# A change to a kernel

A Trainium2 kernel in Tile. Each change is traced through the code before it is run; then its result is given, and at the end why.

## The inputs

From the reference program:

~~~python
D_MODEL = 2048
BATCH = 1
SEQ = 256
DEPTH = 2
N_A_LAYERS = DEPTH // 2
N_B_LAYERS = DEPTH - N_A_LAYERS
SSM_EXPAND = 2
D_INNER = SSM_EXPAND * D_MODEL
SSM_HEAD_DIM = 64
SSM_HEADS = D_INNER // SSM_HEAD_DIM
SSM_GROUPS = 8
SSM_HEADS_PER_GROUP = SSM_HEADS // SSM_GROUPS
SSM_STATE = 128
CONV_K = 4
SSD_CHUNK = 256
CONV_DIM = D_INNER + 2 * SSM_GROUPS * SSM_STATE
A_IN_DIM = D_INNER + CONV_DIM + SSM_HEADS
GNORM_GROUPS = SSM_GROUPS
ATT_HEADS = 16
ATT_HEAD_DIM = D_MODEL // ATT_HEADS
ATT_WIDTH = ATT_HEADS * ATT_HEAD_DIM
B_IN_DIM = 2 * ATT_WIDTH
KV_DIM = 2 * ATT_WIDTH
MOBA_BLOCK = 256
MOBA_TOPK = 3
Q_CHUNK = 32
ROPE_THETA = 10000.0
EPS = 1e-5
kernel_name = "yoco_mamba2_moba_hybrid"
_drawn_inputs = setup_inputs
def setup_inputs(seed: int = 0) -> dict:
    key = jax.random.key(seed)
    ks = jax.random.split(key, 20)
    f32 = jnp.float32
    def nrm(k, shape, scale):
        return jax.random.normal(k, shape, f32) * scale
    def gain(k, shape):
        return 1.0 + 0.01 * jax.random.normal(k, shape, f32)
    dt = jnp.exp(jax.random.uniform(ks[5], (N_A_LAYERS, SSM_HEADS), f32)
                 * (math.log(0.1) - math.log(0.001)) + math.log(0.001))
    dt_bias = dt + jnp.log(-jnp.expm1(-dt))
    return {
        "x": jax.random.normal(ks[0], (BATCH, SEQ, D_MODEL), f32),
        "a_norm_g": gain(ks[1], (N_A_LAYERS, D_MODEL)),
        "a_w_in": nrm(ks[2], (N_A_LAYERS, D_MODEL, A_IN_DIM), D_MODEL ** -0.5),
        "a_conv_w": nrm(ks[3], (N_A_LAYERS, CONV_K, CONV_DIM), CONV_K ** -0.5),
        "a_conv_b": nrm(ks[4], (N_A_LAYERS, CONV_DIM), 0.01),
        "a_dt_bias": dt_bias,
        "a_A_log": jnp.log(jax.random.uniform(ks[6], (N_A_LAYERS, SSM_HEADS), f32, 1.0, 16.0)),
        "a_D": 1.0 + 0.1 * jax.random.normal(ks[7], (N_A_LAYERS, SSM_HEADS), f32),
        "a_gnorm_g": gain(ks[8], (N_A_LAYERS, D_INNER)),
        "a_w_out": nrm(ks[9], (N_A_LAYERS, D_INNER, D_MODEL), D_INNER ** -0.5),
        "kv_norm_g": gain(ks[10], (D_MODEL,)),
        "w_kv": nrm(ks[11], (D_MODEL, KV_DIM), D_MODEL ** -0.5),
        "b_norm_g": gain(ks[12], (N_B_LAYERS, D_MODEL)),
        "b_w_in": nrm(ks[13], (N_B_LAYERS, D_MODEL, B_IN_DIM), D_MODEL ** -0.5),
        "b_w_out": nrm(ks[14], (N_B_LAYERS, ATT_WIDTH, D_MODEL), ATT_WIDTH ** -0.5),
        "final_norm_g": gain(ks[15], (D_MODEL,)),
    }
def setup_inputs(seed=0):
    import zlib
    import numpy as np
    out = dict(_drawn_inputs(seed))
    spreads = {}
    factors = {'a_norm_g': 5.022,
     'a_conv_b': 5.757,
     'a_gnorm_g': 7.993,
     'kv_norm_g': 8.0,
     'b_norm_g': 8.0,
     'final_norm_g': 166.176,
     'a_D': 12.813}
    for name, (base, spread) in spreads.items():
        noise = np.random.default_rng([zlib.crc32(name.encode()), seed]).standard_normal(out[name].shape)
        drawn = base * np.exp(spread * noise) if base else spread * noise
        out[name] = __import__('jax').numpy.asarray(drawn.astype(out[name].dtype))
    for name, factor in factors.items():
        out[name] = (out[name] * factor).astype(out[name].dtype)
    return out
~~~

## The kernel

This version passes the check below. Parts that the changes do not touch are left out, as marked.

~~~python
import math
from contextlib import ExitStack
import concourse.bass as bass
import concourse.tile as tile
from concourse import mybir
from concourse._compat import with_exitstack
from concourse.masks import make_identity
F32 = mybir.dt.float32
F32R = mybir.dt.float32r
I32 = mybir.dt.int32
AF = mybir.ActivationFunctionType
OP = mybir.AluOpType
P = 128
L = 256
D = 2048
DI = 4096
CONV = 6144
NIN = 10304
G = 8
NH = 16
NEG = -1.0e30
EPS = 1e-5
RAW_BUFS = 4
HI_BUFS = 5
LOOK = 3
MAIN_BANKS = 4
LAG = 1500.0
MARGIN = 750.0
MARGIN_PE = 3000.0
ORDER = "B0 d0 C0 x0 z0 x1 z1 z3 x2 B1 z2 x3 o0 o1 C1 x4 o2 z4 x5 z5 o3 x6 z6 o10 x7 o11 o12 o21 z7 o23 o13 o22 o20 p0 p1 p2 p3".split()
LOAD = 4700.0
WRITE = 5000.0
READ = 7000.0
CALM = 7000.0
STREAM = "z7"
LULL = 1500.0
CROSS = 180.0
class Slots:
    def __init__(self, pool, sizes, banks=None):
        self.pool, self.banks, self.held = pool, banks, {}
        self.shape = {t: shape for t, (shape, _) in sizes.items()}
        self.idle = {t: list(range(n)) for t, (_, n) in sizes.items()}
    def free(self, tag):
        return len(self.idle[tag])
    def make(self, tag, i):
        return self.pool.tile(self.shape[tag], F32, name=tag, tag=f"{tag}{i}", bufs=1)
    def take(self, tag):
        assert self.idle[tag], tag
        i = self.idle[tag].pop(0)
        t = self.make(tag, i)
        self.held[t.tensor.name, t.offset] = tag, i
        if self.banks is not None:
            self.banks.add(t.tensor.name)
        return t
    def give(self, key):
        tag, i = self.held.pop(key)
        self.idle[tag].append(i)
class Parts(Slots):
    def __init__(self, pool, tag, place, shape, n):
        super().__init__(pool, {tag: (shape, n)})
        self.place, self.n, self.tile = place, n, None
    def make(self, tag, i):
        if self.tile is None:
            rows, *cols = self.shape[tag]
            self.tile = self.pool.tile([rows, self.n, *cols], F32, name=tag, tag=self.place)
        return self.tile[:, i]
class Clock:
    def __init__(self):
        self.writes, self.reads, self.last, self.banks = {}, {}, 0.0, set()
    def part(self, a):
        if a.tensor.name in self.banks:
            return a.tensor.name, 0, 0
        row = a.ap[0][0]
        first = a.offset % row if row else a.offset
        return a.tensor.name, first, first + sum(step * (n - 1) for step, n in a.ap[1:])
    def after(self, log, part, engine):
        name, lo, hi = part
        return max([end + (engine.latency if by is engine else CROSS) for x, y, end, by in log.get(name, ())
                    if x <= hi and y >= lo], default=0.0)
    def put(self, log, part, end, engine):
        name, lo, hi = part
        log[name] = [e for e in log.get(name, ()) if e[0] < lo or e[1] > hi][-7:] + [(lo, hi, end, engine)]
class Paced:
    def __init__(self, clock, engine, cost, latency):
        self.clock, self.engine, self.cost, self.latency, self.ns = clock, engine, cost, latency, 0.0
    def __getattr__(self, name):
        call = getattr(self.engine, name)
        def run(out, *args, **kw):
            c = self.clock
            ins = [c.part(a) for a in (*args, *kw.values()) if isinstance(a, bass.AP)]
            to = c.part(out)
            start = max([self.ns, c.after(c.writes, to, self), c.after(c.reads, to, self)]
                        + [c.after(c.writes, i, self) for i in ins])
            self.ns = c.last = start + self.cost(name, out, args, kw)
            c.put(c.writes, to, self.ns, self)
            for i in ins:
                c.put(c.reads, i, self.ns, self)
            return call(out, *args, **kw)
        return run
class Side:
    def __init__(self, clock, engines):
        self.gens, self.clock, self.engines = [], clock, engines
    def add(self, gen, ready=None):
        self.gens.append([gen, ready, self.clock.last])
    def advance(self, entry):
        gen, ready, _ = entry
        if ready is not None and not ready():
            return 0
        before = [e.ns for e in self.engines]
        at = 0.0
        try:
# ... lines 112 to 114 left out
        except StopIteration:
            self.gens.remove(entry)
        entry[2] = max([entry[2], at] + [e.ns for e, b in zip(self.engines, before) if e.ns > b])
        return 1
    def some(self, most):
        PE = self.engines[0]
        for entry in list(self.gens):
            if most <= 0 or any(e.ns > PE.ns + LAG for e in self.engines):
                return
            if entry[2] <= PE.ns - (MARGIN_PE if getattr(entry[1], "pe", False) else MARGIN):
                most -= self.advance(entry)
    def step(self):
        return sum([self.advance(entry) for entry in list(self.gens)])
@with_exitstack
def trunk_kernel(ctx: ExitStack, tc: tile.TileContext, x, xT, params, heads, a_w_in, a_w_dt, a_w_out, w_kv, b_w_in,
# ... lines 130 to 132 left out
    def is_ap(v):
        return isinstance(v, bass.AP)
    def pe_cost(name, out, args, kw):
        n = math.prod(out.shape[1:])
        if name == "transpose":
            return n / 1.2
        if kw["rhs"].dtype == F32R:
            return n / 2.4 + 13.5
        return 4 * n / 2.4 * (0.56 if out.shape[0] == 64 else 1.02)
    def act_cost(name, out, args, kw):
        fixed = 50.0 if args[0].tensor.name in clock.banks else 93.0
        return math.prod(out.shape[1:]) / 1.2 + fixed + 94.0 * sum(
            is_ap(kw.get(k)) for k in ("scale", "bias", "accum_out"))
    def dve_cost(name, out, args, kw):
        n = max(math.prod(a.shape[1:]) for a in (out, *filter(is_ap, args)))
        scalars = {"tensor_scalar": args[1:3], "scalar_tensor_tensor": args[1:2]}.get(name, ())
        return n / 0.96 + 69.0 + 60.0 * sum(map(is_ap, scalars))
    PE = Paced(clock, nc.tensor, pe_cost, 0.0)
    ACT = Paced(clock, nc.scalar, act_cost, 143.0)
    DVE = Paced(clock, nc.vector, dve_cost, 127.0)
    POOL, SP = nc.gpsimd, nc.sync
    def dram(t, offset, ap):
        return bass.AP(tensor=t.tensor, offset=t.offset + offset, ap=ap)
    const = ctx.enter_context(tc.tile_pool(name="const", bufs=1))
    big = ctx.enter_context(tc.tile_pool(name="big", bufs=1))
    wts = ctx.enter_context(tc.tile_pool(name="wts", bufs=RAW_BUFS))
    hbm = ctx.enter_context(tc.tile_pool(name="hbm", bufs=1, space=bass.MemoryType.DRAM))
    psum = ctx.enter_context(tc.tile_pool(name="psum", bufs=1, space=bass.MemoryType.PSUM))
    scratch = ExitStack()
    work = scratch.enter_context(tc.tile_pool(name="ssd", bufs=2, reuse_waits="tile"))
    S = [Slots(work, {"T": ([P, 512], 2), "u": ([P, 4, L], 1), "xs": ([P, 4, L], 4), "xd": ([P, 2, 512], 1),
# ... lines 164 to 166 left out
    B = {}
    ctx.enter_context(tc.manual_schedule())
    side = Side(clock, [PE, ACT, DVE])
    def of(tag):
        return next(s for s in (banks, S[0], spare) if tag in s.shape)
    def can(*tags):
        def ready():
            return all(of(t).free(t) >= tags.count(t) for t in tags)
        ready.pe = "s" in tags
        return ready
    def take(tag):
        return of(tag).take(tag)
    freed = []
    def give(*tiles):
        for t in tiles:
            key = t.tensor.name, t.offset
            freed.append((next(s for s in (banks, S[0], spare) if key in s.held), key, clock.last))
    def settle(until):
        for f in [f for f in freed if f[2] <= until]:
            f[0].give(f[1])
            freed.remove(f)
    def force(until):
        settle(math.inf)
        hurry[0] = True
        while not until():
            assert side.step(), "side work waits for itself"
            settle(math.inf)
        hurry[0] = False
    def some(most):
        settle(PE.ns - MARGIN)
        side.some(most)
    def copied(t, begin=0.0, issue=700.0):
        copies[0] = max(PE.ns, copies[0], begin) + issue
        clock.put(clock.writes, clock.part(t), copies[0] + READ, POOL)
        return copies[0] + READ
    hurry = [False]
    quiet = [0.0]
    def lull(more=0.0):
        return hurry[0] or PE.ns >= quiet[0] + more
    def begun_now(begin=0.0):
        quiet[0] = max(PE.ns, quiet[0], begin) + LULL
    def make_room(tag):
        force(can(tag))
    blocks = []
    def block(w, n, ks, operand, form, evac, key):
        blocks.append(dict(w=w, n=n, ks=ks, operand=operand, form=form, evac=evac, key=key))
    units = []
    def lay_out():
        for b in blocks:
            ks = b["ks"][::16 if b["form"] == "dt" else 2]
            if b["form"] == "rows":
                units.extend([(b, k, None) for k in ks[:3]] + [(b, k, j) for j in (0, 1) for k in ks[3:]])
            else:
                units.extend((b, k, None) for k in ks)
        def late(first, n, m):
            i = next(i for i, u in enumerate(units) if u[0] is first)
            p, q = units[i:i + n], units[i + n:i + 2 * n]
            units[i:i + 2 * n] = p[:n - m] + q[:n - m] + p[n - m:] + q[n - m:]
        units[:17] = [units[i] for i in (0, 9, 1, 10, *range(2, 8), 11, 12, 13, 8, *range(14, 17))]
        late(blocks[n_out], 4, 2)
        late(blocks[n_fin], 8, 2)
    RAW, HI, LO = {}, {}, {}
    loads, copies, ended = [0.0], [0.0], {}
    def load(u):
        if u >= len(units) or units[u][2] == 1:
            return
        b, k, _ = units[u]
        if b["form"] == "dt":
            t = wts.tile([P, 16, 64], F32, name="raw_dt", tag="raw")
            SP.dma_start(t.rearrange("p k c -> p (k c)"), b["w"])
        else:
            t = RAW.get(u)
            if t is None:
                t = wts.tile([P, 2, 512], F32, name="raw", tag="raw")
                SP.dma_start(t.rearrange("p i c -> p (i c)"), b["w"][b["n"], k // 2])
        RAW[u] = t
        loads[0] = max(loads[0] + 1200.0, DVE.ns)
        clock.put(clock.writes, clock.part(t), loads[0] + LOAD, SP)
    def split(u):
        b, k, j = units[u]
        if j == 1:
            HI[u], LO[u] = HI.pop(("kept", k)), LO.pop(("kept", k))
            return lambda: None
        t = RAW.pop(u)
        if b["form"] == "dt":
            HI[u] = big.tile([P, 16, P], F32R, name="dtp", tag="y6")
            hi, lo = HI[u][:, :, :64], HI[u][:, :, 64:]
        else:
            hi = wts.tile([P, 2, 512], F32R, name="hi", tag="hi", bufs=HI_BUFS)
            lo = wts.tile([P, 2, 512], F32R, name="lo", tag="lo", bufs=HI_BUFS)
            HI[u], LO[u] = hi, lo
        if j == 0:
            HI["kept", k], LO["kept", k] = hi, lo
        ACT.ns = max(ACT.ns, ended.get(u - HI_BUFS, 0.0))
        if not u:
            def part(i):
                if i == 0:
                    DVE.tensor_copy(hi[:, i, :], t[:, i, :])
                else:
                    ACT.activation(hi[:, i, :], t[:, i, :], AF.Copy)
                yield
                DVE.tensor_sub(lo[:, i, :], t[:, i, :], hi[:, i, :].bitcast(F32))
            return part
        ACT.activation(hi, t, AF.Copy)
        return lambda: DVE.tensor_sub(lo, t, hi.bitcast(F32))
    accs, held = {}, []
    def bank(name):
        t = psum.tile([P, 512], F32, name=name, tag="mm", bufs=MAIN_BANKS)
        clock.banks.add(t.tensor.name)
        return t
    def products(u):
        b, k, row = units[u]
        acc = accs.setdefault(id(b), {})
        if b["form"] == "dt":
            ps, w = bank("ps_dt"), HI.pop(u)
            for i in range(16):
                PE.matmul(ps, lhsT=w[:, i, :], rhs=b["operand"](i), start=i == 0, stop=i == 15)
            b["evac"](ps)
            some(4)
            return
        hi, lo, k0, k1 = HI.pop(u), LO.pop(u), b["ks"][0], b["ks"][-1]
        last = k + 1 == k1
        rows = (0, 1) if row is None else (row,)
        if u < 8:
            x = [b["operand"](k + i) for i in range(2)]
            order = (0, 2, 1, 4, 3, 5) if u == 0 else range(6)
            for j in rows:
                if k == k0:
                    acc[j] = bank("ps")
            for n, (low, w, i) in enumerate([(0, hi, 0), (0, hi, 1), (L, hi, 0), (L, hi, 1), (0, lo, 0), (0, lo, 1)][o]
                                            for o in order):
                for j in rows:
                    PE.matmul(acc[j], lhsT=x[i][:, low + j * P:low + (j + 1) * P], rhs=w[:, i, :],
                              start=k == k0 and n == 0, stop=False)
            for _ in range(1 if u < 4 else 2):
                next(prep)
            return
        for j in rows:
            if k == k0:
                acc[j] = bank("ps")
            for i in range(2):
                xo = b["operand"](k + i)
                first, end = k + i == k0, k + i == k1
                xh, xl = xo[:, j * P:(j + 1) * P], xo[:, L + j * P:L + (j + 1) * P]
                PE.matmul(acc[j], lhsT=xh, rhs=hi[:, i, :], start=first, stop=False)
                PE.matmul(acc[j], lhsT=xl, rhs=hi[:, i, :], start=False, stop=False)
                PE.matmul(acc[j], lhsT=xh, rhs=lo[:, i, :], start=False, stop=end)
                if not end:
                    some(2)
            if last and u == 9:
                held.append((acc[j], j))
            elif last:
                b["evac"](acc[j], j)
            if u == 8:
                next(prep)
            some(2)
    turned = [0]
    def turn(ps, t, rows=None):
        if rows is not None:
            ACT.activation(ps, ps, AF.Copy, scale=rows[:, t:t + 1])
        if t == 0:
            make_room("U")
            st["U"] = take("U")
            turned[0] += 1
            st["D"] = hbm.tile([L, 512], F32, name="turned", tag=f"D{turned[0] % 2}")
        make_room("T")
        T, U, D = take("T"), st["U"], st["D"]
        DVE.transpose(T.rearrange("p (q j l) -> p q j l", q=4, j=4), ps.rearrange("p (j q l) -> p q j l", q=4, j=4))
        SP.dma_start(D[t * P:(t + 1) * P, :], T)
        written = DVE.ns + WRITE
        freed.append((S[0], (T.tensor.name, T.offset), written))
        if t:
            for q in range(4):
                src = bass.AP(tensor=D.tensor, offset=D.offset + q * P, ap=[[512, 32], [32 * 512, 8], [1, P]])
                POOL.dma_start(U[32 * q:32 * q + 32].rearrange("p (b c) -> p b c", b=8), src)
            begun_now(written)
            return U, copied(U, written, 4 * 600.0)
        return U, None
    def by_channel(U):
        return U.rearrange("p (b j l) -> p j b l", b=8, j=4)
    def in_32s(a):
        return a.rearrange("p j (b l) -> p j b l", l=32)
    xt = [big.tile([P, 8, L], F32, name=f"xt{t}", tag=f"y{4 + t}") for t in range(2)]
    xv = x[0].rearrange("(t p) d -> p t d", p=P)
    x01 = big.tile([P, 528], F32, name="x01", tag="y1")
    g_a = x01[:, 0:16]
    def load_x(k, n):
        c = 16 + L * k
        to = x01[:, c if k else 0:c + L] if k < 2 else xt[k // 8][:, k % 8:k % 8 + n, :].rearrange("p k l -> p (k l)")
        SP.dma_start(to, xT[:, c if k else 0:c + n * L])
    def x_pair(k):
        return x01[:, 16:] if k == 0 else xt[k // 8][:, k % 8:k % 8 + 2, :].rearrange("p k l -> p (k l)")
    RAW[0] = wts.tile([P, 2, 512], F32, name="raw", tag="raw")
    for i in range(2):
        load_x(i, 1)
        nc.scalar.dma_start(RAW[0][:, i, :], a_w_in[16, 0][:, i * 512:(i + 1) * 512])
    ident = const.tile([P, P], F32, name="ident")
    make_identity(nc, ident)
    par = const.tile([P, 336], F32, name="par")
    dta = const.tile([64, 2], F32, name="dta")
    tri = const.tile([P, 384], F32, name="tri", tag="c0")
    POOL.memset(tri, 1.0)
    for c in (0, 256):
        POOL.affine_select(out=tri[:, c:c + P], in_=tri[:, c:c + P], compare_op=OP.is_ge, fill=0.0, base=0,
                           pattern=[[1, P]], channel_multiplier=-1)
    def rsqrt(t, count, whole=False):
        v, h, y, a = (t[:, i, :] for i in range(4))
        DVE.tensor_scalar(v, v, 1.0 / count, EPS, op0=OP.mult, op1=OP.add)
        if DVE.ns > PE.ns and not whole:
            yield
        DVE.tensor_scalar(y.bitcast(I32), v.bitcast(I32), 1, None, op0=OP.logical_shift_right)
        DVE.tensor_scalar(h, v, -0.5, None, op0=OP.mult)
        if DVE.ns > PE.ns and not whole:
            yield
        DVE.tensor_scalar(y.bitcast(I32), y.bitcast(I32), -1, 0x5F3759DF, op0=OP.mult, op1=OP.add)
        if DVE.ns > PE.ns and not whole:
            yield
        for _ in range(3):
            DVE.tensor_mul(a, y, y)
            if DVE.ns > PE.ns and not whole:
                yield
            DVE.tensor_mul(a, a, h)
            if DVE.ns > PE.ns and not whole:
                yield
            DVE.scalar_tensor_tensor(y, a, 1.5, y, op0=OP.add, op1=OP.mult)
            if DVE.ns > PE.ns and not whole:
                yield
    def root(t, count):
        v, h, y, a = (t[:, i, :] for i in range(4))
        DVE.tensor_scalar(v, v, 1.0 / count, EPS, op0=OP.mult, op1=OP.add)
        ACT.activation(h, v, AF.Sqrt)
        DVE.reciprocal(y, h)
        DVE.tensor_mul(a, y, y)
        DVE.tensor_mul(a, a, v)
        DVE.tensor_scalar(a, a, -0.5, 1.5, op0=OP.mult, op1=OP.add)
        DVE.tensor_mul(y, y, a)
    ones = const.tile([P, 2], F32, name="ones")
    DVE.memset(ones[:, 0:1], 1.0)
    ACT.activation(ones[:, 1:2], ones[:, 0:1], AF.Sqrt)
    ss = const.tile([P, 2, 4], F32, name="ss")
    early = big.tile([P, 2, 1024], F32, name="early", tag="y0")
    DVE.memset(early[:, 0, 512:512 + P], 1.0)
    warm = take("s")
    def warm_up():
        w = early[:, 0, 512:512 + P]
        PE.matmul(warm.rearrange("p (a c) -> p a c", a=4), lhsT=w, rhs=w[:, None, :].to_broadcast([P, 4, P]),
                  start=True, stop=True)
    warm_up()
    warm_up()
    nt = const.tile([P, 4, 2], F32, name="r0")
    r0 = nt[:, 2, :]
    r0h = const.tile([P, 2], F32, name="r0h")
    def squares(h):
        total, s = early[:, 0, :512], early[:, 1, h % 2 * 512:(h % 2 + 1) * 512]
        v = x_pair(2 * h)
        ACT.activation(s if h else total, v, AF.Square)
        if h:
            DVE.tensor_add(total, total, s)
    def first_norm():
        p = take("s")
        for t in range(2):
            for i in range(2):
                PE.matmul(p[:, t:t + 1], lhsT=early[:, 0, i * L + t * P:i * L + (t + 1) * P], rhs=ones[:, 0:1],
                          start=i == 0, stop=i == 1)
        DVE.tensor_copy(nt[:, 0, :], p[:, 0:2])
        give(p)
        root(nt, D)
        DVE.tensor_scalar(r0h, r0, 0.5, None, op0=OP.mult)
    cbias, cw = par[:, 0:48], par[:, 112:304]
    g_gn, g_kv, g_b, Dv = par[:, 48:80], par[:, 80:96], par[:, 96:112], par[:, 304:336]
    negA = const.tile([64, 1], F32, name="negA")
    def parameters():
        ACT.activation(negA, dta[:, 1:2], AF.Exp)
        DVE.tensor_scalar(negA, negA, -1.0, None, op0=OP.mult)
    def operand(dst, v, gain):
        ACT.activation(dst[:, :L], v, AF.Copy, scale=gain)
        DVE.scalar_tensor_tensor(dst[:, L:], v, gain, dst[:, :L].bitcast(F32), op0=OP.mult, op1=OP.subtract)
    def operands(dst, v, n=L):
        ACT.activation(dst[:, :, :n], v, AF.Copy)
        DVE.tensor_sub(dst[:, :, n:], v, dst[:, :, :n].bitcast(F32))
    hT = big.tile([P, 16, 2 * L], F32R, name="hT", tag="op")
# ... lines 448 to 450 left out
    def h_gen():
        for k in range(16):
            operand(hT[:, k, :], x_pair(k // 2 * 2)[:, k % 2 * L:(k % 2 + 1) * L], g_a[:, k:k + 1])
            st["h", k] = True
            yield
    def dt_evac(ps):
        w = big.tile([P, 5, L], F32, name="dtw", tag="y7")
# ... lines 458 to 467 left out
        give(p)
        DVE.tensor_scalar(v, v, dta[:, 0:1], None, op0=OP.add)
        side.add(dt_gen(w))
    def dt_gen(w):
# ... lines 472 to 476 left out
        DVE.tensor_scalar(m, e, 2.0, None, op0=OP.add)
# ... lines 478 to 486 left out
        DVE.scalar_tensor_tensor(m, m, 1.0, s, op0=OP.add, op1=OP.mult)
        DVE.tensor_scalar(e, u, 0.0, None, op0=OP.max)
        dt = s2
        DVE.scalar_tensor_tensor(dt, m, 2.0, e, op0=OP.mult, op1=OP.add)
        yield
        a, b = m, e
        DVE.tensor_scalar(b, dt, negA, None, op0=OP.mult)
# ... lines 494 to 496 left out
        AC = hbm.tile([64, L], F32, name="AC")
# ... lines 498 to 501 left out
        DVE.tensor_copy(b[0:64, :], dt)
        yield DVE.ns + 3000.0
        yield can("s")
        p = take("s")[:, :L].rearrange("p (t c) -> p t c", t=2)
# ... lines 506 to 508 left out
        dal = const.tile([P, 2, P], F32, name="dal", tag="c1")
# ... lines 510 to 512 left out
    def conv_gen(U, there, c, key, group=None):
# ... lines 514 to 531 left out
        DVE.scalar_tensor_tensor(v, u, 1.0, v, op0=OP.add, op1=OP.mult)
# ... lines 533 to 537 left out
        U = u.rearrange("p j l -> p (j l)")
# ... lines 539 to 541 left out
        X = hbm.tile([P, 1024], F32, name="turned_x", tag=f"X{group % 2}")
        SP.dma_start(X, U)
        written = DVE.ns + WRITE
        for b in range(4):
            src = bass.AP(tensor=X.tensor, offset=X.offset + b * L, ap=[[1024, 32], [32 * 1024, 4], [1, L]])
            POOL.dma_start(U[32 * b:32 * b + 32].rearrange("p (a c) -> p a c", a=4), src)
        yield copied(U, written, 4 * 600.0)
        yield lambda: "dal" in st and can("xd")()
        xd = take("xd")
        for t in range(2):
# ... lines 552 to 557 left out
    def conv_evac(c, key, group=None):
        def evac(ps, t):
            U, there = turn(ps, t, r0)
            if t:
                side.add(conv_gen(U, there, c, key, group))
        return evac
    def cb_gen(q):
        B, C = st.pop(("B", q)), st.pop(("C", q))
        yield max(when["B", q], when["C", q])
        for j in range(4):
            yield can("s", "cb")
# ... lines 569 to 576 left out
    def c_evac(q):
        base = conv_evac(40 + 4 * q, ("C", q))
        def evac(ps, t):
            base(ps, t)
            if t:
                side.add(cb_gen(q), lambda: ("B", q) in st and ("C", q) in st)
        return evac
    def em_gen(g, j):
        c = 4 * g + j
        E = take("em")
        AC = st["AC"]
        R = bass.AP(tensor=AC.tensor, offset=AC.offset + 2 * c * L, ap=[[0, P], [L, 2], [1, L]])
# ... lines 589 to 600 left out
        st["em", g, j], when["em", g, j] = E, clock.last
        st["ems", g] = st.get(("ems", g), 0) + 1
        if st["ems", g] == 4:
            give(st["cb", g])
    def y_gen(g):
        yield lambda: ("xd", g) in st and st.get(("ems", g)) == 4
        yield max(when["xd", g], *(when["em", g, j] for j in range(4)))
        yield can("s", "s")
        xd, y = st["xd", g], st["xs", g]
        Q = []
        for i in (0, 2):
            q = take("s").rearrange("p (j l) -> p j l", j=2)
            Q.append(q)
            for j in (i, i + 1):
                E = st.pop(("em", g, j))
# ... lines 616 to 640 left out
    def norm_gen(g):
        y = st.pop(("y", g))
        if g == 4:
            yield lambda: st.get(("n", 3)) == 4
        if g > 4:
            yield lambda: ("done", "o13" if g == 7 else "o3") in st
        s = big.tile([P, 4, L], F32, name="squares", tag=f"y{g % 5}")
        ACT.activation(s, y, AF.Square)
# ... lines 649 to 661 left out
        R = s[:, 0, :]
# ... lines 663 to 670 left out
        yn[g] = big.tile([P, 4, 2 * L], F32R, name=f"yn{g}", tag=f"y{g % 5}")
# ... lines 672 to 676 left out
    def z_gen(U, there, g):
        yield there
        if g in (1, 3):
            yield lambda: g == 1 or st.get(("n", 1)) == 4
            z = big.tile([P, 1024], F32, name=f"z{g}", tag="y4")
        else:
            yield can("z")
            z = take("z")
        ACT.activation(z, U, AF.Tanh)
        yield
        DVE.scalar_tensor_tensor(z, z, 1.0, U, op0=OP.add, op1=OP.mult)
        give(U)
        st["z", g] = z
    def z_evac(g):
        def evac(ps, t):
            U, there = turn(ps, t, r0h)
            if t:
                side.add(z_gen(U, there, g))
        return evac
    def x_evac(g):
        base = conv_evac(4 * g, ("xs", g), g)
        def evac(ps, t):
            base(ps, t)
            if not t:
                return
            for j in range(4):
                side.add(em_gen(g, j), lambda: "AC" in st and can("em")() and lull())
            side.add(y_gen(g))
            side.add(norm_gen(g), lambda: st.get(("n", g)) == 4)
        return evac
    def h_op(k):
        return hT[:, k, :]
    def open_b():
        force(lambda: not side.gens)
        scratch.close()
        p = scratch.enter_context(tc.tile_pool(name="att", bufs=2, reuse_waits="tile"))
        B["p"] = p
        S[0] = Slots(p, {"T": ([P, 512], 2), "U": ([P, 1024], 3), "q": ([P, 2, L], 2),
                         "Es": ([P, 2, 384], 2), "m": ([P, 16], 2), "PT": ([P, 2, 384], 1)})
        B["x1T"] = [p.tile([P, 8, L], F32, name=f"x1T{i}", tag=f"V{i}", bufs=1) for i in range(2)]
        cs = p.tile([P, 2, L], F32, name="cs", bufs=1)
        POOL.dma_start(cs, rope_cs)
        B["cs"] = cs
        negm = const.tile([P, L], F32, name="negm", tag="c1")
        POOL.memset(negm, 0.0)
        POOL.affine_select(out=negm[:, P:], in_=negm[:, P:], compare_op=OP.is_ge, fill=NEG, base=0,
                           pattern=[[-1, P]], channel_multiplier=1)
        B["negm"] = negm
    def x1_load(t):
        for n in range(4):
            yield lambda: lull(LULL) and ("o", n) in st and can("T")()
            x1, w, c = B["x1"][t], take("T"), slice(n * 512, (n + 1) * 512)
            POOL.dma_start(w, xv[:, t, c])
            begun_now()
            yield copied(w)
            DVE.tensor_add(x1[:, c], x1[:, c], w)
            give(w)
            st["x1", t] = n
# ... lines 735 to 754 left out
    def x1_turned(n):
        x1, c = B["x1"], slice(n * 512, (n + 1) * 512)
        yield can("U")
        W = take("U")
        X = hbm.tile([L, 512], F32, name="turned_x1", tag=f"X1{n % 2}")
        for t in range(2):
            T = W[:, t * 512:(t + 1) * 512]
            DVE.transpose(T.rearrange("p (q j l) -> p q j l", q=4, j=4),
                          x1[t][:, c].rearrange("p (j q l) -> p q j l", q=4, j=4))
            SP.dma_start(X[t * P:(t + 1) * P, :], T)
        written = DVE.ns + WRITE
        freed.append((S[0], (W.tensor.name, W.offset), written))
        U = B["x1T"][0][:, n * 4:n * 4 + 4, :].rearrange("p k l -> p (k l)")
# ... lines 768 to 787 left out
    def out_evac(n, first, last):
        def evac(ps, t):
            if "x1" not in B:
                B["x1"] = [big.tile([P, D], F32, name=f"x1{i}", tag=f"y{7 - i}") for i in range(2)]
            v = B["x1"][t][:, n * 512:(n + 1) * 512]
            if first:
# ... lines 794 to 796 left out
                return
            if last and st.get(("x1", t), -1) < n:
                force(lambda: st.get(("x1", t), -1) >= n)
            DVE.tensor_add(v, ps, v)
            if t == 0 or not last:
                return
            if n == 0:
                B["kvop"] = big.tile([P, 16, 2 * L], F32R, name="kvop", tag="op")
            side.add(x1_gen(n) if n > 1 else x1_turned(n))
            if n == 3:
                side.add(r1_gen())
                B["K"] = [big.tile([P, 8, L], F32, name=f"K{i}", tag=f"y{4 + i}") for i in range(2)]
        return evac
    def r1_gen():
        yield lambda: all(("squares", n, t) in st for n in range(4) for t in range(2))
        p = B["p"]
        r1 = p.tile([P, 4, 2], F32, name="r1", bufs=1)
# ... lines 814 to 817 left out
        r1h = p.tile([P, 2], F32, name="r1h", bufs=1)
        DVE.tensor_scalar(r1h, r1, 0.5, None, op0=OP.mult)
        B["r1h"] = r1h
        yield can("s")
        R = take("s")[:, :L]
# ... lines 823 to 825 left out
        rB = const.tile([P, L], F32, name="rB", tag="c0")
# ... lines 827 to 829 left out
        csr = p.tile([P, 2, L], F32, name="csr", bufs=1)
        DVE.tensor_mul(csr, B["cs"], rB[:, None, :].to_broadcast([P, 2, L]))
        B["csr"] = csr
        bop = [big.tile([P, 4, 2 * L], F32R, name=f"bop{i}", tag=f"y{i}") for i in range(4)]
        B["bop"] = bop
        for k in range(0, 16, 2):
            yield PE.ns + CALM
            i = k % 8 // 4 * 4
            w = by_channel(B["x1T"][0][:, i:i + 4, :].rearrange("p k l -> p (k l)")) if k < 8 else in_32s(B["x1T"][1][:, i:i + 4, :])
            w = w[:, k % 4:k % 4 + 2]
            for e in range(2):
# ... lines 841 to 845 left out
        B["V"] = [p.tile([P, 2, 1024], F32, name=f"V{i}", tag=f"V{i}", bufs=1) for i in range(2)]
# ... lines 847 to 849 left out
    for name in ORDER:
# ... lines 851 to 854 left out
        elif kind in "BCxz":
            col = {"B": 16, "C": 18, "x": 8, "z": 0}[kind] + i
            evac = {"B": lambda q: conv_evac(32 + 4 * q, ("B", q)), "C": c_evac, "x": x_evac, "z": z_evac}[kind](i)
            block(a_w_in, col, range(16), h_op, "x", evac, "h")
        else:
            n = i % 10
            ks = range(8 * (i // 10), 8 * (i // 10) + 8) if kind == "o" else range(24, 32)
            if name == "p0":
                n_out = len(blocks)
            block(a_w_out, n, ks, lambda k: yn[k // 4][:, k % 4, :], "x", out_evac(n, i < 10 and kind == "o", kind == "p"), "yn")
    def rope(dst, u, cs):
        tmp = take("T")
        t, dst = in_32s(tmp.rearrange("p (h l) -> p h l", h=2)), in_32s(dst)
        cos, sin = (in_32s(cs[:, i:i + 1, :]).to_broadcast([P, 2, 8, 32]) for i in range(2))
        DVE.tensor_mul(t[0:64], u[64:128], sin[64:128])
        DVE.tensor_mul(t[64:128], u[0:64], sin[0:64])
        DVE.tensor_mul(dst, u, cos)
        DVE.tensor_add(dst, dst, t)
        give(tmp)
    class Half:
        def __init__(self, U, i, left):
            self.U, self.heads, self.left = U, by_channel(U)[:, 2 * i:2 * i + 2], left
        def read(self):
            self.left[0] -= 1
            if not self.left[0]:
                give(self.U)
    def two(U):
        left = [2]
        return [Half(U, i, left) for i in range(2)]
    def k_evac(n):
        def gen(half, there, h):
            yield there
            yield can("T")
            rope(B["K"][h // 8][:, h % 8:h % 8 + 2, :], half.heads, B["csr"])
            half.read()
            st["k", h] = True
        def evac(ps, t):
            U, there = turn(ps, t)
            if t:
                for i, half in enumerate(two(U)):
                    side.add(gen(half, there, 4 * n + 2 * i), lambda: "csr" in B)
        return evac
    def v_evac(n):
        def evac(ps, t):
            if "V" not in B:
                force(lambda: "V" in B)
            ACT.activation(B["V"][n // 2][:, t, n % 2 * 512:(n % 2 + 1) * 512], ps, AF.Copy,
                           scale=B["r1h"][:, t:t + 1])
            if n == 3 and t:
                B["oop"] = big.tile([P, 16, 2 * L], F32R, name="oop", tag="op")
        return evac
    scale = float(P) ** -0.5
    def att_gen(half, there, h0):
# ... lines 908 to 910 left out
        q = take("q")
        rope(q, half.heads, B["cs"])
        half.read()
        yield lambda: ("k", h0) in st and can("Es", "m")()
        E, m = take("Es"), take("m")
        Kh = [B["K"][h0 // 8][:, h0 % 8 + e, :] for e in range(2)]
        Vh = [B["V"][h0 // 8][:, :, (h0 % 8 + e) * P:(h0 % 8 + e + 1) * P] for e in range(2)]
        for e in range(2):
# ... lines 919 to 924 left out
            yield
            DVE.tensor_tensor_reduce(E[:, e, 0:128], Sc[:, 0:128], negm[:, P:], 1.0, NEG, OP.add, OP.max,
                                     m[:, 2 * e:2 * e + 1])
            DVE.tensor_tensor_reduce(E[:, e, 128:384], Sc[:, 128:384], negm, 1.0, NEG, OP.add, OP.max,
                                     m[:, 2 * e + 1:2 * e + 2])
            give(Sc)
# ... lines 931 to 944 left out
        W = take("PT")
        DVE.transpose(W.rearrange("p e l -> p (e l)").rearrange("p (b k l) -> p k b l", b=4, k=6),
                      E.rearrange("p e (k b l) -> p (e k) b l", k=3, b=4))
        X = hbm.tile([P, 768], F32, name="turned_E", tag=f"E{h0 // 2 % 2}")
        SP.dma_start(X, W.rearrange("p e l -> p (e l)"))
        written = DVE.ns + WRITE
        freed.append((S[0], (W.tensor.name, W.offset), written))
        for b in range(4):
# ... lines 953 to 973 left out
        gate = st.pop(("gate", h0))
        DVE.tensor_mul(gate.heads, in_32s(o), gate.heads)
        give(o)
        yield
        operands(in_32s(B["oop"][:, h0:h0 + 2, :]), gate.heads, 8)
        gate.read()
        st["op", h0] = st["op", h0 + 1] = True
    def q_evac(n):
        def evac(ps, t):
            U, there = turn(ps, t)
            if t:
                for i, half in enumerate(two(U)):
                    side.add(att_gen(half, there, 4 * n + 2 * i))
        return evac
    def gate_gen(U, there, n):
        yield there
        for c in (slice(0, 512), slice(512, 1024)):
            yield can("T")
            th = take("T")
            ACT.activation(th, U[:, c], AF.Tanh, scale=0.5)
            yield
            DVE.scalar_tensor_tensor(U[:, c], th, 1.0, U[:, c], op0=OP.add, op1=OP.mult)
            give(th)
        for i, half in enumerate(two(U)):
            st["gate", 4 * n + 2 * i] = half
    def zb_evac(n):
        def evac(ps, t):
            U, there = turn(ps, t)
            if t:
                side.add(gate_gen(U, there, n))
        return evac
    def b_op(k):
        return B["bop"][k // 4][:, k % 4, :]
# ... lines 1007 to 1010 left out
    for kind, n in ("z0", "q0", "q1", "q2", "z1", "q3", "z2", "z3"):
        n = int(n)
        if kind == "q":
            block(b_w_in, n, range(16), b_op, "x", q_evac(n), "b")
        else:
            block(b_w_in, 4 + n, range(16), b_op, "x", zb_evac(n), "b")
    def fin_add(n, t, ps):
        v = B["x1"][t][:, n * 512:(n + 1) * 512]
        DVE.tensor_add(v, ps, v)
        make_room("T")
        s = take("T")
        ACT.activation(s, v, AF.Square, accum_out=ss[:, t, n:n + 1])
        give(s)
        return v
    def fin_evac(n):
        def evac(ps, t):
            if n == 1 and t == 0:
                ACT.activation(ones[:, 1:2], ones[:, 0:1], AF.Sqrt)
            if n == 0 and t == 0:
                B["gf"] = big.tile([P, D], F32, name="gf", tag="y0")
                POOL.dma_start(B["gf"], dram(final_norm_g, 0, [[0, P], [1, D]]))
            v = fin_add(n, t, ps)
            DVE.tensor_mul(v, v, B["gf"][:, n * 512:(n + 1) * 512])
        return evac
    def fin_part():
        p = B["p"].tile([P, 2], F32, name="part", bufs=1)
        DVE.tensor_reduce(p, ss[:, :, 0:3], axis=mybir.AxisListType.X, op=OP.add)
        DVE.tensor_scalar(p, p, 1.0 / D, EPS, op0=OP.mult, op1=OP.add)
        B["part"] = p
    def last_evac(ps, t):
        if t == 0:
            fin_part()
        o, gf = B["x1"][t], B["gf"]
        v, v2 = o[:, 1536:1792], o[:, 1792:]
        DVE.tensor_add(v, ps[:, :256], v)
        DVE.tensor_add(v2, ps[:, 256:], v2)
        make_room("T")
        sq, w = take("T"), B["p"].tile([P, 7], F32, name="sfin", bufs=2)
        s, s2, b, m, h, y, a = (w[:, i:i + 1] for i in range(7))
        ACT.activation(sq[:, :256], v, AF.Square, accum_out=s)
        DVE.scalar_tensor_tensor(sq[:, 256:], v2, 1.0, v2, op0=OP.mult, op1=OP.mult, accum_out=s2)
        give(sq)
        DVE.scalar_tensor_tensor(b, s2, 1.0 / D, B["part"][:, t:t + 1], op0=OP.mult, op1=OP.add)
        ACT.activation(y, s, AF.Sqrt, bias=b, scale=1.0 / D)
        DVE.scalar_tensor_tensor(m, s, 1.0 / D, b, op0=OP.mult, op1=OP.add)
        DVE.tensor_scalar(h, m, -0.5, None, op0=OP.mult)
        DVE.reciprocal(y, y)
        DVE.scalar_tensor_tensor(a, y, h, y, op0=OP.mult, op1=OP.mult)
        DVE.scalar_tensor_tensor(y, a, 1.5, y, op0=OP.add, op1=OP.mult)
        for engine, c, e in ((DVE, 0, 256), (ACT, 256, 1024), (DVE, 1024, 1536), (None, 1536, 2048)):
            if engine is ACT:
                ACT.activation(o[:, c:e], o[:, c:e], AF.Copy, scale=y)
            elif engine is DVE:
                DVE.tensor_scalar(o[:, c:e], o[:, c:e], y, None, op0=OP.mult)
            else:
                DVE.scalar_tensor_tensor(o[:, c:e], o[:, c:e], y, gf[:, c:e], op0=OP.mult, op1=OP.mult)
            SP.dma_start(dram(out, t * P * D + c, [[D, P], [1, e - c]]), o[:, c:e])
    n_fin = len(blocks)
    for n in range(4):
        block(b_w_out, n, range(16), lambda k: B["oop"][:, k, :], "rows" if n == 3 else "x",
              last_evac if n == 3 else fin_evac(n), "op")
    names = {id(blocks[i]): name for i, name in names.items()}
    lay_out()
    first_p = next(i for i, u in enumerate(units) if u[0] is blocks[n_out])
    prep = h_gen()
    load(0)
    load(1)
    load_x(2, 2)
    load(2)
    load_x(4, 2)
    load(3)
    part = split(0)
    for i in range(2):
        half = part(i)
        for step in (half, prep) if i == 0 else (prep, half):
            next(step)
        next(half, None)
    banks.give((warm.tensor.name, warm.offset))
    load(4)
    load_x(6, 2)
    begun = 1
    for u in range(len(units)):
        while begun <= min(u + (1 if u < 4 else 2 if u < 8 else LOOK), len(units) - 1):
            split(begun)()
            load(begun + RAW_BUFS)
            if begun < 5:
                load_x(6 + 2 * begun, 2)
            if begun == 5:
                SP.dma_start(par, params)
                SP.dma_start(dta, heads)
            begun += 1
        for h in {3: (0,), 4: (1,), 5: (2,), 6: (3,), 7: (4,), 9: (5,), 10: (6, 7)}.get(u, ()):
            squares(h)
        if u == 11:
            first_norm()
            for ps, j in held:
                blocks[0]["evac"](ps, j)
            parameters()
        if u == 12:
            DVE.tensor_scalar(par[:, 0:48], par[:, 0:48], 0.5, None, op0=OP.mult)
            DVE.tensor_scalar(cw, cw, 0.5, None, op0=OP.mult)
        b, k, _ = units[u]
        need = b["key"], k + (15 if b["form"] == "dt" else 1)
        if need not in st:
            force(lambda: need in st)
        if u == first_p + 4:
            open_b()
        products(u)
        ended[u] = PE.ns
        if k + 2 > b["ks"][-1]:
            st["done", names.get(id(b))] = True
    scratch.close()
_OUTS = [((1, 256, 2048), 'float32')]
def _rope_table():
    import numpy as _np
    f = _np.float32
    inv = f(10000.0) ** (-_np.arange(0, 128, 2, dtype=f) / f(128))
    ang = _np.arange(256, dtype=f)[:, None] * inv[None, :]
    cos, sin = _np.cos(ang).T, _np.sin(ang).T
    return _np.ascontiguousarray(_np.stack([_np.concatenate([cos, cos]), _np.concatenate([sin, -sin])], axis=1),
                                 dtype=f)
def _laid_out(inputs):
    import numpy as _np
    def tiles(w):
        k, n = w.shape
        return w.reshape(k // 256, 2, 128, n // 512, 512).transpose(3, 0, 2, 1, 4).reshape(n // 512, k // 256, 128, 1024)
    def channels(v):
        return v.reshape(-1, 128).T
    i = {n: _np.asarray(a) for n, a in inputs.items()}
    w = i["a_w_in"][0]
    first = w.shape[1] - 64
    dt = w[:, first:].reshape(16, 128, 64).transpose(1, 0, 2).reshape(128, 1024)
    conv = _np.concatenate([channels(i["a_conv_w"][0][t]) for t in range(4)], axis=1)
    d = _np.repeat(i["a_D"][0].reshape(32, 2), 64, axis=1).T
    params = _np.concatenate([channels(i["a_conv_b"]), channels(i["a_gnorm_g"]),
                              channels(i["kv_norm_g"]), channels(i["b_norm_g"]), conv, d], axis=1)
    heads = _np.stack([i["a_dt_bias"][0], i["a_A_log"][0]], axis=1)
    xt = _np.concatenate([channels(i["a_norm_g"]), i["x"][0].T.reshape(16, 128, 256).transpose(1, 0, 2).reshape(128, 4096)], axis=1)
    return [("x", i["x"]), ("xT", xt), ("params", params), ("heads", heads), ("a_w_in", tiles(w[:, :first])), ("a_w_dt", dt),
            ("a_w_out", tiles(i["a_w_out"][0])), ("w_kv", tiles(i["w_kv"])), ("b_w_in", tiles(i["b_w_in"][0])),
            ("b_w_out", tiles(i["b_w_out"][0])), ("final_norm_g", i["final_norm_g"]), ("rope_cs", _rope_table())]
def kernel(**inputs):
    import numpy as _np
    import concourse.bacc as _bacc
    import concourse.tile as _tile
    from concourse import mybir as _mybir
    from concourse.bass_utils import run_bass_kernel_spmd as _run
    nc = _bacc.Bacc("TRN2", target_bir_lowering=False, num_devices=1)
    arrays, args = {}, []
    named = [(n, _np.ascontiguousarray(a)) for n, a in _laid_out(inputs)]
    for name, a in named:
        arrays[f"in_{name}_dram"] = a
        args.append(nc.dram_tensor(f"in_{name}_dram", a.shape, _mybir.dt.from_np(a.dtype), kind="ExternalInput").ap())
    for i, (shape, dtype) in enumerate(_OUTS):
        dt = _mybir.dt.from_np(_np.dtype(dtype))
        args.append(nc.dram_tensor(f"out_{i}_dram", shape, dt, kind="ExternalOutput").ap())
    with _tile.TileContext(nc) as tc:
        trunk_kernel(tc, *args)
    r = _run(nc, [arrays], core_ids=[0])
    got = tuple(r.results[0][f"out_{i}_dram"] for i in range(len(_OUTS)))
    return got[0]
~~~

## The check

Each version is built for the chip and then run in the instruction-level simulator with its race detector on. The run must end, and the outputs must be finite and agree with the reference within bounds. A version can fail by a data race, a semaphore race, a deadlock, NaN or inf, wrong values, a read of memory that it has not written, or a refusal by the build. The simulator fills memory that was never written with NaN and refuses most reads of bytes that still belong to an earlier tile. Tile gives a tile its slot at its first write; tiles of one tag take their slots in the order in which the code first writes them, while other ready work may be reordered; a deadlock over slots is found when the kernel is built.

## Change 1, to the kernel above

~~~diff
--- before.py
+++ after.py
@@ -20,8 +20,9 @@
 NH = 16
 NEG = -1.0e30
 EPS = 1e-5
-RAW_BUFS = 4
+RAW_BUFS = 5
 HI_BUFS = 5
+LO_BUFS = 4
 LOOK = 3
 MAIN_BANKS = 4
 LAG = 1500.0
@@ -253,11 +254,14 @@
             hi, lo = HI[u][:, :, :64], HI[u][:, :, 64:]
         else:
             hi = wts.tile([P, 2, 512], F32R, name="hi", tag="hi", bufs=HI_BUFS)
-            lo = wts.tile([P, 2, 512], F32R, name="lo", tag="lo", bufs=HI_BUFS)
+            spill = j == 0 and k + 2 > b["ks"][-1]
+            lo = wts.tile([P, 2, 512], F32R, name="lo", tag="raw" if spill else "lo",
+                          bufs=RAW_BUFS if spill else LO_BUFS)
             HI[u], LO[u] = hi, lo
         if j == 0:
             HI["kept", k], LO["kept", k] = hi, lo
         ACT.ns = max(ACT.ns, ended.get(u - HI_BUFS, 0.0))
+        DVE.ns = max(DVE.ns, ended.get(u - LO_BUFS, 0.0))
         if not u:
             def part(i):
                 if i == 0:
@@ -1088,11 +1092,16 @@
     banks.give((warm.tensor.name, warm.offset))
     load(4)
     load_x(6, 2)
+    loaded = [5]
+    def load_to(u):
+        while loaded[0] <= u:
+            load(loaded[0])
+            loaded[0] += 1
     begun = 1
     for u in range(len(units)):
         while begun <= min(u + (1 if u < 4 else 2 if u < 8 else LOOK), len(units) - 1):
             split(begun)()
-            load(begun + RAW_BUFS)
+            load_to(begun + (4 if begun < 9 else RAW_BUFS))
             if begun < 5:
                 load_x(6 + 2 * begun, 2)
             if begun == 5:
~~~

### Trace

1. The diff in order.
- Constants: `RAW_BUFS` goes 4 to 5, `LO_BUFS = 4` is new, `HI_BUFS` stays 5. Tags `raw`, `lo` and `hi` of pool `wts`.
- `split`: `lo` gets `LO_BUFS` slots. With `spill` true it goes under tag `raw` with `RAW_BUFS` instead.
- `split`: `DVE.ns` is raised to `ended.get(u - LO_BUFS, 0.0)`. This is the pacing model only.
- Main loop: `load_to`, with counter `loaded = [5]`, replaces `load(begun + RAW_BUFS)`. The distance is 4 while `begun < 9`, then 5.
- PSUM banks, semaphores and DRAM layouts are not named.

2. Space. A `raw` tile is 2·512·4 = 4096 bytes per partition (the dt form, 16·64·4, is the same), as are `hi` and `lo`. Before: 4+5+5 = 14 slots. After: 5+5+4 = 14 slots. The sum is unchanged at 57344 bytes. The spilled tile has the same size as the others of its tag, and the pool default `bufs=RAW_BUFS` equals its explicit `bufs`, so tag `raw` is asked for with one count throughout.

3. Are all units loaded once, before their split? Before the loop, `load(0)` through `load(4)` are issued, so `loaded[0]` = 5 is right. `begun`=1 gives `load_to(5)`, which loads 5. `begun`=8 gives `load_to(12)`, which loads 12. `begun`=9 gives `load_to(14)`, which loads 13 and 14. From there each trip adds one. Near the end `load` returns at `u >= len(units)` while the counter still advances, so nothing loops for ever. Units with third field 1 return at once and `split` never pops `RAW` for them. `split(u)` therefore always finds `RAW[u]`.

4. Does any load wait for a raw slot that is released only by later code? Five slots: raw 13 needs the slot of raw 8 and raw 14 that of raw 9. Both loads are emitted after `split(begun)()` with `begun`=9, so the readers of 8 and 9 (the ACT copy and `DVE.tensor_sub`) are already emitted. In steady state load b+5 follows split b, exactly five back. At the start, loads 0 to 4 fill five fresh slots, and load 5 at `begun`=1 needs raw 0, whose split ended before the loop. Every wait points to earlier code.

5. Four `lo` slots with `LOOK = 3`: can DVE wait for a matmul not yet emitted? First trips: u=0 splits 1, u=1 splits 2, u=2 splits 3, u=3 splits 4. Split 4 needs the slot of lo 0, read by `products(0)`. At u=4, splits 5 and 6 need lo 1 and lo 2, whose products have been emitted. At u=7, split 9 needs lo 5. At u=8, splits 10 and 11 need lo 6 and lo 7, and `products(7)` was just emitted. In the middle, at u the split of u+3 needs lo u−1, from `products(u-1)`, one trip earlier. The margin is now zero, but the wait is on earlier code. The dt unit (index 13 after the reorder) takes no `lo`, which only loosens the count around it.

6. That DVE instruction now stalls the in-order DVE queue until `products(u-1)` ends. Could those products need a later DVE instruction? Their operands come from `split(u-1)`, from `h_gen`, which `next(prep)` steps in earlier code, and from side work that the `need not in st` test forces before `products`. A new accumulator bank likewise depends on evacuations in earlier emitted code. No edge runs forward. The cost is time, not a cycle.

7. The "rows" block, n=3 of `b_w_out`. `ks` is 0,2,…,14. The units are k=0,2,4 with None, then j=0 for 6,8,10,12,14, then j=1 for the same five. Five `lo` tiles must live together from the j=0 pass into the j=1 pass, and `lo` has only four slots. Does the fifth deadlock? `spill = j == 0 and k + 2 > b["ks"][-1]`: with `ks[-1]`=15, only k=14 gives 16 > 15. So lo 6, 8, 10 and 12 take the four `lo` slots and lo 14 takes a raw slot. Lo 12 needs the slot of lo 4; `split` of k=12 is emitted at the trip of k=6, after `products` of k=4. Hi 14 needs the slot of hi 4, five back, also consumed. The five kept hi tiles fill `HI_BUFS` exactly, as before the change.

8. The spilled tile inside tag `raw`. The first-write order is …, r4, r6, r8, r10, r12, r14, spill. Five back is r6, read by the split of k=6, which was emitted earlier. The tile being split, r14, holds another slot, so `tensor_sub` reads `t` and writes a distinct tile. No raw load follows: j=1 units load nothing, and the visible block list ends here, because the second `late` moves units of the first two final blocks only. The spill can therefore hold its slot to the end.

The block-building lines 851–854 and 1007–1010 are left out, so another "rows" block cannot be excluded by print; the only printed "rows" is n=3.

9. Is the spill legal and found under its name? It is an F32R tile written whole by `DVE.tensor_sub(lo, t, hi.bitcast(F32))`, SBUF to SBUF, then used as `rhs` by fp32r matmuls as every `lo` is. The tag gives only the slot; the handle keeps its own dtype. `HI["kept", k], LO["kept", k] = hi, lo` stores it, and the j=1 `split` pops it into `LO[u]`. Each is popped once. `products` for j=0 pops `LO[u]`, a separate key. No unwritten bytes are read.

10. Ordering of reuse: a DMA into a raw slot after ACT and DVE reads, DVE into a `lo` slot after PE reads, DVE into the former r6. All are tile-to-tile reuses within one pool, so Tile draws their waits. The Trainium skill's DMA page warns that issue order on a queue is not completion order; here each consumer waits on the loaded tile itself, not on a queue position, so a deeper prefetch leaves no unordered access.

11. The clock line. `u` in `split` is the begun unit, usually current+3, so `ended[u-4]` is the PE time after the previous products. `DVE.ns` is lifted to at most `PE.ns`, so the `PE.ns + LAG` guard in `some` cannot be tripped by the lift alone. It does move side work: the `if DVE.ns > PE.ns and not whole` yields, `written = DVE.ns + WRITE`, and `loads[0]`. Could a moved generator touch a slot early? `Slots.take` asserts a free slot after `can`; shared `y` tags are guarded by state, such as `("n", 3)`, `("done", ...)` and `need in st`, in the printed parts. `force` settles at infinity before stepping. The bodies of `advance`, `norm_gen`, `conv_gen`, `y_gen` and others are partly left out, so an assertion "side work waits for itself" under the new order cannot be ruled out wholly, but no printed line leads there.

12. Values. The products, their order within a bank and the start/stop flags are unchanged, and the moved emission alters no operand in the printed lines.

13. Weighing. The riskiest new access is the fifth kept `lo` in the final block, which four slots could not hold; the `spill` expression sends it to a raw slot whose former tile was already split, with no load behind it. The zero-margin `lo` rotation closes on `products(u-1)` being emitted before `split(u+3)`. What remains is the shifted side order through partly unseen generators. The version is expected to pass.

Verdict before the run: it passes the check (chance of passing: 88 in 100).

### Result

The version passed the check.

## Why change 1 passed

A near version deadlocked:

~~~text
DeadlockException: Deadlock detected!
Tile lo_132 (needed by I-136, InstTensorTensor from kernel.py::98) is waiting for a slot of tag 'raw0' of pool 'wts' (bufs=1); all of that tag's slots are held by raw_77.
Tile hi_226 (needed by I-228, InstActivation from kernel.py::98) is waiting for a slot of tag 'hi' (without tag= or offset=, a tile's tag is its name) of pool 'wts' (bufs=5); all of that tag's slots are held by hi_131, hi_141, hi_163, hi_185, hi_205.
If the tiles on a line above must be live at the same time, raise bufs= for their tag or give some of them another tag.
  line 1168, in kernel: with _tile.TileContext(nc) as tc:
~~~

From that version to this one (the hunks that bear on the fault; 2 others are left out):

~~~diff
--- before.py
+++ after.py
@@ -21,6 +21,7 @@
 NEG = -1.0e30
 EPS = 1e-5
-RAW_BUFS = 9
+RAW_BUFS = 5
 HI_BUFS = 5
+LO_BUFS = 4
 LOOK = 3
 MAIN_BANKS = 4
@@ -228,6 +229,4 @@
     RAW, HI, LO = {}, {}, {}
     loads, copies, ended = [0.0], [0.0], {}
-    def slot(u):
-        return u % RAW_BUFS
     def load(u):
         if u >= len(units) or units[u][2] == 1:
@@ -235,13 +234,13 @@
         b, k, _ = units[u]
         if b["form"] == "dt":
-            t = wts.tile([P, 16, 64], F32, name="raw_dt", tag=f"raw{slot(u)}", bufs=1)
+            t = wts.tile([P, 16, 64], F32, name="raw_dt", tag="raw")
             SP.dma_start(t.rearrange("p k c -> p (k c)"), b["w"])
         else:
             t = RAW.get(u)
             if t is None:
-                t = wts.tile([P, 2, 512], F32, name="raw", tag=f"raw{slot(u)}", bufs=1)
+                t = wts.tile([P, 2, 512], F32, name="raw", tag="raw")
                 SP.dma_start(t.rearrange("p i c -> p (i c)"), b["w"][b["n"], k // 2])
         RAW[u] = t
-        loads[0] = max(loads[0] + 1200.0, ended.get(u - RAW_BUFS, 0.0))
+        loads[0] = max(loads[0] + 1200.0, DVE.ns)
         clock.put(clock.writes, clock.part(t), loads[0] + LOAD, SP)
     def split(u):
@@ -256,9 +255,12 @@
         else:
             hi = wts.tile([P, 2, 512], F32R, name="hi", tag="hi", bufs=HI_BUFS)
-            lo = wts.tile([P, 2, 512], F32R, name="lo", tag=f"raw{slot(u)}", bufs=1)
+            spill = j == 0 and k + 2 > b["ks"][-1]
+            lo = wts.tile([P, 2, 512], F32R, name="lo", tag="raw" if spill else "lo",
+                          bufs=RAW_BUFS if spill else LO_BUFS)
             HI[u], LO[u] = hi, lo
         if j == 0:
             HI["kept", k], LO["kept", k] = hi, lo
         ACT.ns = max(ACT.ns, ended.get(u - HI_BUFS, 0.0))
+        DVE.ns = max(DVE.ns, ended.get(u - LO_BUFS, 0.0))
         if not u:
             def part(i):
@@ -359,5 +361,5 @@
     def x_pair(k):
         return x01[:, 16:] if k == 0 else xt[k // 8][:, k % 8:k % 8 + 2, :].rearrange("p k l -> p (k l)")
-    RAW[0] = wts.tile([P, 2, 512], F32, name="raw", tag="raw0", bufs=1)
+    RAW[0] = wts.tile([P, 2, 512], F32, name="raw", tag="raw")
     for i in range(2):
         load_x(i, 1)
@@ -1095,8 +1091,21 @@
         next(half, None)
     banks.give((warm.tensor.name, warm.offset))
+    load(4)
+    load_x(6, 2)
+    loaded = [5]
+    def load_to(u):
+        while loaded[0] <= u:
+            load(loaded[0])
+            loaded[0] += 1
     begun = 1
     for u in range(len(units)):
         while begun <= min(u + (1 if u < 4 else 2 if u < 8 else LOOK), len(units) - 1):
             split(begun)()
+            load_to(begun + (4 if begun < 9 else RAW_BUFS))
+            if begun < 5:
+                load_x(6 + 2 * begun, 2)
+            if begun == 5:
+                SP.dma_start(par, params)
+                SP.dma_start(dta, heads)
             begun += 1
         for h in {3: (0,), 4: (1,), 5: (2,), 6: (3,), 7: (4,), 9: (5,), 10: (6, 7)}.get(u, ()):
~~~

The easiest break was where `lo` gets its memory. Its first write, `DVE.tensor_sub`, also reads the raw tile `t`, so `lo` must not wait for that raw tile's slot.

The near version did this: raw and `lo` of unit u both used `tag=f"raw{slot(u)}"` with `bufs=1`. The message shows `lo_132` waiting for `raw0`, held by `raw_77`. That is likely `RAW[0]`: unit 0's subtraction waits for a slot that is not free until the subtraction has read it. The `hi_226` line likely follows: `hi_131` stays held because products needing `lo_132` cannot run. Rule, from the message and the kernel's slot rules: a tile gets its slot at first write, and a tag with no free slot waits for a release.

Here `tag="raw" if spill else "lo"` separates them. The one spill, k=14 of the "rows" block, goes into a five-slot tag: the order r6, r8, r10, r12, r14, spill hands it r6's slot, already split, while r14 stays in its own. No raw load follows, since `units[u][2] == 1` returns. Without the spill, the fifth kept `lo` would wait for k=6's second-row products, queued behind the products that need it (not run). In the rotation, split u+3 reuses the `lo` of u−1, whose products are already emitted.

On a chip. No chip run of this version is shown, and a pass in the simulator leaves that open.

The trace in hindsight. Steps 7 and 8 decided it: lo 6, 8, 10 and 12 fill the four `lo` slots, lo 14 goes to a raw slot, and r14 is not the slot it takes. Recounted, steps 4 and 5 also hold: loads stay at five back, and split 11 at u=8 needs lo 7.



Step 8 rested on left-out block-building lines for there being no other "rows" block, and step 11 on partly left-out generators for the shifted side work. The pass shows that neither broke this build and simulator run; it does not show that no other "rows" block exists.

To carry over. When a buffer shares a tag with the buffer its first writer reads, check that the tag has another slot already released at that write; when slots are cut, count the tiles kept alive together across a second pass.
